# A change to a kernel

A Trainium2 kernel in raw Bass. Each change is traced through the code before it is run; then its result is given, and at the end why.

## The inputs

From the reference program:

~~~python
D_MODEL = 1024
BATCH = 1
SEQ = 256
DEPTH = 2
CHUNK = 64
N_META = 16
N_PAD = CHUNK - N_META
N_MIXERS = 2
RMS_EPS = 1e-6
L2_EPS = 1e-6
GDN_QK_HEADS = 8
GDN_V_HEADS = 16
GDN_HEAD_DIM = 128
GDN_CONV = 4
GDN_KEY_DIM = GDN_QK_HEADS * GDN_HEAD_DIM
GDN_VAL_DIM = GDN_V_HEADS * GDN_HEAD_DIM
GDN_QKV_DIM = 2 * GDN_KEY_DIM + GDN_VAL_DIM
GDN_IN = GDN_QKV_DIM + GDN_VAL_DIM + 2 * GDN_V_HEADS
ML_HEADS = 4
ML_QK_DIM = 128
ML_V_DIM = 256
ML_GATE_CAP = 15.0
ML_QK_TOT = ML_HEADS * ML_QK_DIM
ML_V_TOT = ML_HEADS * ML_V_DIM
ML_IN = 2 * ML_QK_TOT + 2 * ML_V_TOT + 2 * ML_HEADS
FFN_DIM = 2816
FFN_CONV = 3
N_GDN_LAYERS = (DEPTH + 1) // 2
N_ML_LAYERS = DEPTH // 2
CONV_WIDTH = 512
CONV_K = 3
SWA_HEADS = 8
SWA_KV_HEADS = 2
SWA_HEAD_DIM = 64
WINDOW = 128
SWA_BLOCK = 128
GLA_HEADS = 4
GLA_DK = 64
GLA_DV = 128
GLA_GATE_RANK = 16
GLA_GATE_TAU = 16.0
GLA_CHUNK = 64
MLA_HEADS = 4
MLA_Q_RANK = 256
MLA_KV_RANK = 128
MLA_NOPE = 64
MLA_ROPE = 32
MLA_V = 128
MLA_BLOCK = 128
def setup_inputs(seed=0):
    out = dict(first_inputs(seed))
    for name, value in second_inputs(seed + 1).items():
        if name != "x":
            out[name + "_2"] = value
    return out
def setup_inputs(seed=0):
    import zlib
    import numpy as np
    out = dict(_drawn_inputs(seed))
    spreads = {}
    factors = {'ev_sinks_2': 8.0,
     'od_gla_w_gate_2': 3.784,
     'od_gla_b_gate_2': 8.0,
     'od_gla_norm_g_2': 8.0,
     'od_mla_q_norm_g_2': 8.0,
     'od_mla_kv_norm_g_2': 8.0}
    for name, (base, spread) in spreads.items():
        noise = np.random.default_rng([zlib.crc32(name.encode()), seed]).standard_normal(out[name].shape)
        drawn = base * np.exp(spread * noise) if base else spread * noise
        out[name] = __import__('jax').numpy.asarray(drawn.astype(out[name].dtype))
    for name, factor in factors.items():
        out[name] = (out[name] * factor).astype(out[name].dtype)
    return out
~~~

## The kernel

This version passes the check below. Parts that the changes do not touch are left out, as marked.

~~~python
from contextlib import ExitStack
import numpy as np
import concourse.bass as bass
from concourse import mybir
from concourse.alu_op_type import AluOpType as ALU
F32 = mybir.dt.float32
F32R = mybir.dt.float32r
ACT = mybir.ActivationFunctionType
AX = mybir.AxisListType.X
P = 128
D = 1024
KC = D // P
N_META, SEQ = 16, 256
T1 = N_META + SEQ
T2 = SEQ
# ... lines 16 to 34 left out
AHEAD = 3
# ... lines 36 to 91 left out
PHASES = [("gdn_in", "tiles", 48), ("gdn_out", "wide", 16), ("up0", "tiles", 44), ("down0", "wide", 22),
          ("ml_in", "tiles", 25), ("ml_out", "wide", 8), ("up1", "tiles", 44), ("down1", "wide", 22),
          ("ev_in", "tiles", 18), ("ev_out", "wide", 8), ("up2", "tiles", 44), ("down2", "wide", 22),
          ("od_in", "tiles", 17), ("od_out", "wide", 8), ("up3", "tiles", 44), ("down3", "wide", 22)]
# ... lines 96 to 100 left out
COUNT = {n: c for n, _, c in PHASES}
# ... lines 102 to 140 left out
def lay_out(a):
# ... lines 142 to 147 left out
        both = np.stack([gate.reshape(D, FC, P), up.reshape(D, FC, P)], 2).reshape(D, 2 * f)
        return [tile_blocks(both), wide_blocks(down)]
    ev, od = a["ev_w_in_2"][0], a["od_w_in_2"][0]
    heads = np.arange(1536, 2048).reshape(8, 64)
    order = np.concatenate([np.r_[heads[t], heads[t + 4]] for t in range(4)])
    evw = np.concatenate([ev[:, :1536], ev[:, order], ev[:, 2048:]], 1)
    evo = a["ev_w_out_2"][0]
    evo = np.concatenate([evo[:512], evo[order - 1024]], 0)
    kr = od[:, 1936:1968]
    none = np.zeros((D, 48), np.float32)
    odw = np.concatenate([od[:, :1024], od[:, 1040:1936], od[:, 1024:1040], none, kr, none[:, :32]] + [kr[:, SWAP]] * 4, 1)
# ... lines 159 to 184 left out
        both = np.stack([cw[:, :f].reshape(4, FC, P), cw[:, f:].reshape(4, FC, P)], 2).reshape(4, 2 * f)
# ... lines 186 to 214 left out
def build(nc, stream, params, consts, mla, hs_in, out, table):
# ... lines 216 to 240 left out
    big, hf = shared("big", [P, 48, T1], "hf", [P, 48, T1])
# ... lines 242 to 244 left out
    bank = [ctx.enter_context(nc.psum_tensor(f"bank{i}", [P, 512], F32)) for i in range(8)]
# ... lines 246 to 259 left out
    bank_free = sem("bank_free")
# ... lines 261 to 282 left out
    def split_hi(act, n, i=0):
        s = n % SLOTS
        act.wait_ge(block_loaded[s], i * (16 * 8 // SLOTS) + 16 * (n // SLOTS + 1))
        if n >= SLOTS:
            act.wait_ge(block_used, i * 8 + (n - SLOTS + 1))
        nc.scalar.activation(whi[:, s, :], raw[:, s, :], ACT.Copy).then_inc(hi_split, 1)
# ... lines 289 to 292 left out
    def fourth(phase):
        return FIRST_BLOCK[phase] + AHEAD
    def split_all(engine, split, phase, lo=0, count=None):
        b0 = FIRST_BLOCK[phase] + AHEAD + lo
        n = min(count or COUNT[phase] - lo, NBLOCKS - b0)
        if n >= 16:
            with engine.Fori(0, n // 8) as i:
                for j in range(8):
                    split(engine, b0 + j, i)
        for j in range(n // 8 * 8 if n >= 16 else 0, n):
            split(engine, b0 + j)
# ... lines 304 to 308 left out
    def pe_tiles(pe, phase, g0, name, count=None, meanwhile=lambda k: None):
        b0, n = FIRST_BLOCK[phase], count or COUNT[phase]
        T = width(phase)
        mm = nc.tensor.matmul
        for k in range(KC + 1):
            if k < KC:
                w = slice(k * P, (k + 1) * P)
                pe.wait_ge(*S("norm", "act").at(f"{name}_hi{k}"))
                for j in range(AHEAD):
                    o, s = rhs_out(g0 + j, phase), (b0 + j) % SLOTS
                    if k == 0:
                        pe.wait_ge(block_split, b0 + j + 1)
                        pe.wait_ge(bank_free, g0 + j + 1)
                    mm(o, whi[:, s, w], xs[:, k, 0:T], start=(k == 0), stop=False)
                    mm(o, wlo[:, s, w], xs[:, k, 0:T], start=False, stop=False)
            if k:
                meanwhile(k - 1)
                w = slice((k - 1) * P, k * P)
                pe.wait_ge(*S("norm", "dve").at(f"{name}_lo{k - 1}"))
                for j in range(AHEAD):
                    last = mm(rhs_out(g0 + j, phase), whi[:, (b0 + j) % SLOTS, w], xs[:, KC + k - 1, 0:T], start=False, stop=(k == KC))
                    if k == KC:
                        last.then_inc(block_used, 1)
        def tile(j, i=0):
            g = g0 + j
            pe.wait_ge(block_split, i * 8 + (b0 + j + 1))
            pe.wait_ge(bank_free, i * 8 + (g + 1))
            for k in range(KC):
                last = three(rhs_out(g, phase), (b0 + j) % SLOTS, k, xs[:, k, 0:T], xs[:, KC + k, 0:T], k == 0, k == KC - 1)
            last.then_inc(block_used, 1)
        turns = (n - AHEAD) // 8
        with pe.Fori(0, turns) as i:
            for j in range(AHEAD, AHEAD + 8):
                tile(j, i)
        for j in range(AHEAD + turns * 8, n):
            tile(j)
    def width(phase):
        if FIRST_BLOCK[phase] < FIRST_BLOCK["ev_in"]:
            return T1
        return TB if phase in ("up2", "od_in", "up3") else T2
    def rhs_out(g, phase):
        return bank[g % 8][:, 0:width(phase)]
    def wide_done(engine, phase, m):
        if m < 7:
# ... lines 353 to 359 stand in the diff
            at = k if i is None else i * 8 + k
            lo = n + k if i is None else i * 8 + (n + k)
            pe.wait_ge(block_split, (0 if i is None else i * 8) + (b0 + k + 1))
            ready(pe, k, i)
            for m in range(8):
                if k == 0 and i is None:
                    pe.wait_ge(bank_free, g0 + m + 1)
                    bank_ready(pe, (g0 + m) % 8)
# ... lines 368 to 374 stand in the diff
            with pe.Fori(0, 2) as i:
                for k in range(1, 9):
                    rows(k, i)
            for k in range(17, 22):
                rows(k)
        else:
            for k in range(n):
                rows(k)
    def pe_sum(pe, name, g, src, T):
        pe.wait_ge(bank_free, g + 1)
        for m in range(KC):
            pe.wait_ge(*S("norm", "act").at(f"{name}_{m}"))
            last = nc.tensor.matmul(bank[g % 8][:, 0:T], ones, src(m), start=(m == 0), stop=(m == KC - 1))
        last.then_inc(*S("norm", "pe").mark(name))
    def act_scale(act, name, g, dst, T, count, eps):
        act.wait_ge(*S("norm", "pe").at(name))
        nc.scalar.activation(dst, bank[g % 8][:, 0:T], ACT.Ln, bias=eps, scale=1.0 / count).then_inc(bank_free, 1)
        act.wait_ge(bank_free, 8 + g + 1)
        nc.scalar.activation(dst, dst, ACT.Exp, scale=-0.5).then_inc(*S("norm", "act").mark(f"{name}_scale"))
    def pre_pe(pe, name, g):
        pe_sum(pe, name, g, lambda m: sq[:, m, :], T1)
    def pre_act(act, name, g, ready, meanwhile=lambda: None):
        for m in range(KC):
            ready(act, m)
            nc.scalar.activation(sq[:, m, :], hs[:, m, :], ACT.Square).then_inc(*S("norm", "act").mark(f"{name}_{m}"))
        meanwhile()
        act_scale(act, name, g, rs[:, 0, :], T1, D, eps_1)
        pre_act_hi(act, name)
    def pre_dve(dve, name, row):
        dve.wait_ge(*S("norm", "act").at(f"{name}_scale"))
        for m in range(KC):
            nc.vector.scalar_tensor_tensor(y[:, m, :], hs[:, m, :], pv("norm_w", row * KC + m), rs[:, 0, :],
                                           ALU.mult, ALU.mult).then_inc(*S("norm", "dve").mark(f"{name}_x{m}"))
        for m in range(KC):
            dve.wait_ge(*S("norm", "act").at(f"{name}_hi{m}"))
            nc.vector.tensor_tensor(xs[:, KC + m, :], y[:, m, :], xs[:, m, :].bitcast(F32), ALU.subtract
                                    ).then_inc(*S("norm", "dve").mark(f"{name}_lo{m}"))
    def pre_act_hi(act, name):
        for m in range(KC):
            act.wait_ge(*S("norm", "dve").at(f"{name}_x{m}"))
            nc.scalar.activation(xs[:, m, :], y[:, m, :], ACT.Copy).then_inc(*S("norm", "act").mark(f"{name}_hi{m}"))
    def mix_act(act, name, src, n, ready):
        ready(act)
        for k in range(n):
            nc.scalar.activation(hf[:, k, 0:src(k).shape[1]], src(k), ACT.Copy).then_inc(*S("norm", "act").mark(f"{name}_hi{k}"))
    def mix_dve(dve, name, src, n, ready):
        ready(dve)
        for k in range(n):
            T = src(k).shape[1]
# ... lines 424 to 430 stand in the diff
                pe.wait_ge(bank_free, g + 1)
            who, mark, ap = src(m)
            pe.wait_ge(*S("norm", who).at(mark))
            last = nc.tensor.matmul(bank[g % 8][:, 0:T], ones, ap, start=first, stop=last_one)
        if last_one:
            last.then_inc(*S("norm", "pe").mark(name))
    def post_src(name):
# ... lines 438 to 454 stand in the diff
        v = S("norm", "dve")
        def scaled(m):
            dve.wait_ge(*S("norm", "act").at(f"{name}_{m}"))
            nc.vector.tensor_scalar(y[:, m, :], bank[(g - 8 + m) % 8][:, 0:T1], pv("norm_w", row * KC + m), None, ALU.mult).then_inc(bank_free, 1)
        scaled(0)
        for m in range(1, FIRST_SUM):
            dve.wait_ge(*S("norm", "act").at(f"{name}_{m}"))
# ... lines 462 to 470 stand in the diff
        v = S("norm", "dve")
        nc.vector.tensor_tensor(y[:, m, :], y[:, m, :], rs[:, 1, :], ALU.mult).then_inc(*v.mark(f"{name}_y{m}"))
        dve.wait_ge(*v.at(f"{name}_y{m}"))
        nc.vector.tensor_tensor(hs[:, m, :], hs[:, m, :], y[:, m, :], ALU.add).then_inc(*v.mark(f"{name}_h{m}"))
    def pair_sum(dve, name, m, T):
        v = S("norm", "dve")
        dve.wait_ge(*S("norm", "act").at(f"{name}_{m}"))
        nc.vector.tensor_tensor(sq[:, m, 0:T], sq[:, m - 1, 0:T], sq[:, m, 0:T], ALU.add).then_inc(*v.mark(f"{name}_pair{m}"))
    def pairs_in_wave(pe, name, g, T):
        def src(m):
            return "dve", f"{name}_pair{m}", sq[:, m, 0:T]
        def meanwhile(k):
            if k % 2 == 0 and k:
                sums_pe(pe, name, src, g, ((k - 1, k == 2, False),), T)
            if k == KC - 1:
                sums_pe(pe, name, src, g, ((KC - 1, False, True),), T)
        return meanwhile
    def next_dve(dve, post, name, row, phase):
        def lo(m):
            dve.wait_ge(*S("norm", "act").at(f"{name}_hi{m}"))
            nc.vector.scalar_tensor_tensor(xs[:, KC + m, :], hs[:, m, :], pv("norm_w", row * KC + m), xs[:, m, :].bitcast(F32),
                                           ALU.mult, ALU.subtract).then_inc(*S("norm", "dve").mark(f"{name}_lo{m}"))
        for m in range(KC):
            add_y(dve, post, m)
            if m:
                lo(m - 1)
            if m % 2 == 0 and m:
                pair_sum(dve, name, m - 1, T1)
        lo(KC - 1)
        pair_sum(dve, name, KC - 1, T1)
        split_lo(dve, fourth(phase))
    def next_act(act, post, name, row, g, phase):
        for m in range(KC):
            act.wait_ge(*S("norm", "dve").at(f"{post}_h{m}"))
            nc.scalar.activation(xs[:, m, :], hs[:, m, :], ACT.Copy, scale=pv("norm_w", row * KC + m)).then_inc(*S("norm", "act").mark(f"{name}_hi{m}"))
            nc.scalar.activation(sq[:, m, :], hs[:, m, :], ACT.Square).then_inc(*S("norm", "act").mark(f"{name}_{m}"))
            if m == 4:
                split_hi(act, fourth(phase))
# ... lines 509 to 520 left out
    def last_act(act, post, name):
        for m in range(KC):
            act.wait_ge(*S("norm", "dve").at(f"{post}_h{m}"))
            nc.scalar.activation(xs[:, m, 0:T2], X(m), ACT.Copy).then_inc(*S("norm", "act").mark(f"{name}_hi{m}"))
            if m == 4:
                split_hi(act, fourth("ev_in"))
# ... lines 527 to 532 left out
    def conv_rest(dve, steps_, first, tag, tiles, i, taps):
        for tap in range(1, taps):
            for a, (bk, slot, w) in enumerate(tiles):
# ... lines 536 to 539 left out
                if tap == taps - 1 and a == 1:
                    ins.then_inc(bank_free, 2)
# ... lines 542 to 547 left out
    def pairs(engine, pair, steps_=None):
# ... lines 549 to 556 left out
    def ffn_tiles(f, g0, j, i, base):
# ... lines 558 to 564 left out
        return [(bank[(g0 + t + a) % 8], 2 * j + a, w[a]) for a in range(2)]
    TAIL = 4
    w_bias = head_v[:, 0:8]
    def ffn_act(act, f, g0):
        st, v, b0, c0 = S("ffn", "act"), S("ffn", "dve"), FIRST_BLOCK[f"up{f}"], CONV0[f"up{f}"]
        def pair(j, i, base):
            t, ii = base + 2 * j, 0 if i is None else i
            tiles = ffn_tiles(f, g0, j, i, base)
            split_hi(act, b0 + t + TAIL, ii)
            act.wait_ge(conv_taken, ii * 8 + (c0 + t + 2))
            if f < 2:
# ... lines 576 to 578 left out
                split_hi(act, b0 + t + 1 + TAIL, ii)
                act.wait_ge(bank_free, ii * 8 + (8 + g0 + t + 2))
                o = cv[:, 2 * j, :]
                nc.scalar.activation(o, o, ACT.Silu).then_inc(*st.mark(f"silu{f}_{base}_{j}"))
            else:
                for a in range(2):
# ... lines 585 to 587 left out
                    if a == 0:
                        act.wait_ge(*st.at(f"wb{f}_{base}_{j}0", i))
                        nc.scalar.activation(cv[:, 2 * j, 0:T2], tiles[0][0][:, 0:T2], ACT.Silu, bias=wb).then_inc(*st.mark(f"silu{f}_{base}_{j}"))
                        split_hi(act, b0 + t + 1 + TAIL, ii)
        pairs(act, pair, st)
    def ffn_dve(dve, f, g0):
        st, a_, b0 = S("ffn", "dve"), S("ffn", "act"), FIRST_BLOCK[f"up{f}"]
        T = T1 if f < 2 else T2
        dve.wait_ge(*S("norm", "act").at(f"pre{2 * f + 1}_scale" if f < 2 else f"ln{2 * f - 4}v_scale"))
        def pair(j, i, base):
            t, ii = base + 2 * j, 0 if i is None else i
            tiles = ffn_tiles(f, g0, j, i, base)
            def scaled(a):
                dve.wait_ge(block_used, ii * 8 + (b0 + t + a + 1))
                u = tiles[a][0][:, 0:T]
                nc.vector.tensor_tensor(u, u, rs[:, 0, 0:T], ALU.mult).then_inc(*st.mark(f"u{f}_{base}_{j}{a}"))
            scaled(0)
            split_lo(dve, b0 + t + TAIL, ii)
            scaled(1)
# ... lines 607 to 609 left out
            else:
                split_lo(dve, b0 + t + 1 + TAIL, ii)
                dve.wait_ge(*a_.at(f"wb{f}_{base}_{j}1", i))
                nc.vector.scalar_tensor_tensor(cv[:, 2 * j + 1, 0:T2], tiles[1][0][:, 0:T2], w_bias[:, 2 * j + 1:2 * j + 2], cv[:, 2 * j, 0:T2],
                                               ALU.add, ALU.mult).then_inc(bank_free, 2)
        pairs(dve, pair, st)
    def ffn_pool(pool, f, g0):
        st, T = S("ffn", "pool"), T1 if f < 2 else T2
        def pair(j, i, base):
# ... lines 619 to 621 left out
            hi = hf[:, k if i is None else i * 4 + k, 0:T]
            lo = hf[:, FC + k if i is None else i * 4 + (FC + k), 0:T]
# ... lines 624 to 627 left out
            else:
                pool.wait_ge(bank_free, ii * 8 + (8 + g0 + base + 2 * j + 2))
# ... lines 630 to 633 left out
    def ffn_ready(f):
        def ready(pe, k, i):
            c = 8 + CONV0[f"up{f}"] + 2 * (k + 1)
            pe.wait_ge(conv_taken, c if i is None else i * 16 + c)
        return ready
    G, _g = {}, 0
    for name, n in (("pre0", 1), ("gdn_g", 1), ("gdn_in", 32), ("gdn_out", 8), ("post0", 1), ("pre1", 1), ("up0", 44), ("down0", 8),
                    ("post1", 1), ("pre2", 1), ("ml_in", 25), ("ml_out", 8), ("post2", 1), ("pre3", 1), ("up1", 44),
                    ("down1", 8), ("post3", 1),
                    ("ev_in", 18), ("ev_out", 8), ("lm0", 1), ("lv0", 1), ("up2", 44), ("down2", 8), ("lm1", 1), ("lv1", 1),
                    ("od_in", 17), ("od_out", 8), ("lm2", 1), ("lv2", 1), ("up3", 44), ("down3", 8), ("lm3", 1), ("lv3", 1)):
        G[name] = _g
        _g += n
    def used_after(phase):
        return FIRST_BLOCK[phase] + COUNT[phase]
# ... lines 649 to 697 left out
    def gates_pe(pe, name, g, cols, base, width, T, rhs, ready):
        w = pv(base, 0, KC * width).rearrange("p (k n) -> p k n", k=KC)
        for n, (lo, m) in enumerate(cols):
            pe.wait_ge(bank_free, g + n + 1)
            for k in range(KC):
                if n == 0:
                    pe.wait_ge(*ready(k))
                last = nc.tensor.matmul(bank[(g + n) % 8][0:m, 0:T], w[:, k, lo:lo + m], rhs(k), start=(k == 0), stop=(k == KC - 1))
            last.then_inc(*S("gates", "pe").mark(f"{name}{n}"))
    def gdn_gates_act(act):
        g, a_ = G["gdn_g"], S("gdn", "act")
# ... lines 709 to 711 left out
        A(row_x, bank[g % 8][0:GROWS, 0:T1], ACT.Identity, bias=rows("gdn_dt"), scale=rows("gdn_sign")).then_inc(bank_free, 1)
        act.wait_ge(bank_free, 8 + g + 1)
# ... lines 714 to 722 left out
    def gdn_gates_dve(dve):
        v, a_ = S("gdn", "dve"), S("gdn", "act")
# ... lines 725 to 728 left out
    def gdn_squares_pool(pool):
        pl, c0 = S("gdn", "pool"), CONV0["gdn_in"]
# ... lines 731 to 739 left out
    def gdn_in_dve(dve):
        st_, g0, b0 = S("gin", "dve"), G["gdn_in"], FIRST_BLOCK["gdn_in"]
        dve.wait_ge(bank_free, 8 + g0)
        with dve.Fori(0, 4) as i, st_.repeat(4):
            for j in range(4):
                split_lo(dve, b0 + 2 * j + AHEAD, i)
                conv_rest(dve, st_, S("gin", "act"), f"c{j}", gdn_in_tiles(j, i), i, 4)
                split_lo(dve, b0 + 2 * j + AHEAD + 1, i)
    def gdn_in_act(act):
        st_, g0, b0, c0 = S("gin", "act"), G["gdn_in"], FIRST_BLOCK["gdn_in"], CONV0["gdn_in"]
        with act.Fori(0, 4) as i, st_.repeat(4):
            for j in range(4):
                split_hi(act, b0 + 2 * j + AHEAD, i)
# ... lines 753 to 756 left out
                split_hi(act, b0 + 2 * j + AHEAD + 1, i)
                act.wait_ge(bank_free, i * 8 + (8 + g0 + 2 * j + 2))
# ... lines 759 to 761 left out
    def z_pe(pe, j):
        n = Z0 + j
        pe.wait_ge(block_split, n + 1)
        if j < 2:
            pe.wait_ge(bank_free, 8 + G["gdn_in"] + 28)
        else:
            pe.wait_ge(*S("gdn", "act").at(f"z{j - 2}"))
# ... lines 769 to 771 left out
    def z_out_act(act, j):
        act.wait_ge(block_used, Z0 + j + 1)
        nc.scalar.activation(big[:, 32 + j, :], bank[3 + j % 2][:, 0:T1], ACT.Copy).then_inc(*S("gdn", "act").mark(f"z{j}"))
    def gdn_pe(pe):
        m, v, a_, pl = S("gdn", "pe"), S("gdn", "dve"), S("gdn", "act"), S("gdn", "pool")
# ... lines 777 to 779 left out
        pe.wait_ge(bank_free, 8 + G["gdn_out"])
# ... lines 781 to 1065 left out
    def gdn_banks_read(pe, b):
        pe.wait_ge(*S("gdn", "dve").at(f"f{8 + B_OUT.index(b)}"))
    def gdn_act(act):
        m, v, a_, pl = S("gdn", "pe"), S("gdn", "dve"), S("gdn", "act"), S("gdn", "pool")
        A = nc.scalar.activation
        split = lambda j: split_hi(act, Z0 + j + AHEAD)
# ... lines 1072 to 1197 left out
        def row_scale(g):
# ... lines 1199 to 1202 left out
            A(o_row, bank[7][0:GROWS, 0:T1], ACT.Ln, scale=1.0 / GD, bias=con_eps[0:GROWS, 1:2]).then_inc(*a_.mark(f"ln{g}"))
            act.wait_ge(*a_.at(f"ln{g}"))
# ... lines 1205 to 1236 left out
    def gdn_hi(act, k):
        act.wait_ge(*S("gdn", "pe").at(f"P{NSTEP - 1}"))
        act.wait_ge(*S("gdn", "dve").at(f"f{k}"))
        nc.scalar.activation(hf[:, k, :], big[:, 32 + k, :], ACT.Copy).then_inc(*S("norm", "act").mark(f"gdn_hi{k}"))
# ... lines 1241 to 1243 left out
    def gdn_dve(dve):
        m, v, a_, pl = S("gdn", "pe"), S("gdn", "dve"), S("gdn", "act"), S("gdn", "pool")
        tt, ts, stt = nc.vector.tensor_tensor, nc.vector.tensor_scalar, nc.vector.scalar_tensor_tensor
        split = lambda j: split_lo(dve, Z0 + j + AHEAD)
# ... lines 1248 to 1403 left out
    def gdn_scaled(dve, h, b):
        dve.wait_ge(*S("gdn", "pe").at(f"r{h}"))
        dve.wait_ge(*S("gdn", "pool").at(f"x{h}"))
        nc.vector.scalar_tensor_tensor(big[:, 32 + h, :], bank[b][:, 0:T1], pv("gdn_norm"), big[:, 32 + h, :], ALU.mult, ALU.mult
                                       ).then_inc(*S("gdn", "dve").mark(f"f{h}"))
    def gdn_lo(dve, k):
        dve.wait_ge(*S("norm", "act").at(f"gdn_hi{k}"))
        nc.vector.tensor_tensor(hf[:, 16 + k, :], big[:, 32 + k, :], hf[:, k, :].bitcast(F32), ALU.subtract).then_inc(*S("norm", "dve").mark(f"gdn_lo{k}"))
# ... lines 1412 to 1414 left out
    def gdn_pool(pool):
        m, v, a_, pl = S("gdn", "pe"), S("gdn", "dve"), S("gdn", "act"), S("gdn", "pool")
# ... lines 1417 to 1466 left out
    def ml_gates_act(act, split):
        g, s, v = G["ml_in"], S("ml", "act"), S("ml", "dve")
# ... lines 1469 to 1471 left out
        A(f_row, bank[g % 8][32:32 + MH, 0:T1], ACT.Copy).then_inc(bank_free, 1)
# ... lines 1473 to 1487 left out
    def scan(dve, s, tag, src, other, op, T, meanwhile=lambda n: None):
        step, n = 1, 0
        while step < T:
# ... lines 1491 to 1495 left out
            meanwhile(n)
# ... lines 1497 to 1499 left out
    def ml_tile_dve(dve, t, i=0):
        b0, g0 = FIRST_BLOCK["ml_in"], G["ml_in"]
        if t:
            dve.wait_ge(block_used, i * 8 + (b0 + t + 1))
            dst = big[:, t - 1, :] if t < 9 else big[:, i * 8 + (t - 1), :]
            nc.vector.tensor_tensor(dst, bank[(g0 + t) % 8][:, 0:T1], rs[:, 0, :], ALU.mult).then_inc(bank_free, 1)
        split_lo(dve, b0 + t + TAIL, i)
    def ml_gates_dve(dve):
        s, a_ = S("ml", "dve"), S("ml", "act")
        ts, stt, tt = nc.vector.tensor_scalar, nc.vector.scalar_tensor_tensor, nc.vector.tensor_tensor
        dve.wait_ge(*S("norm", "act").at("pre2_scale"))
        dve.wait_ge(bank_free, 8 + G["ml_in"] + 1)
# ... lines 1512 to 1536 left out
    def ml_in_act(act):
        g0, b0, a_ = G["ml_in"], FIRST_BLOCK["ml_in"], S("ml", "act")
        ml_gates_act(act, lambda t: split_hi(act, b0 + t + TAIL))
        for t in range(AHEAD, 17):
            split_hi(act, b0 + t + TAIL)
        for t in range(17, 25):
            split_hi(act, b0 + t + TAIL)
            act.wait_ge(bank_free, 8 + g0 + t + 1)
            nc.scalar.activation(big[:, t - 1, :], big[:, t - 1, :], ACT.Sigmoid).then_inc(*a_.mark("og" if t == 24 else f"og{t}"))
    def ml_pe(pe):
        m, v, a_, pl = S("ml", "pe"), S("ml", "dve"), S("ml", "act"), S("ml", "pool")
        mm = nc.tensor.matmul
        pe.wait_ge(bank_free, 8 + G["ml_out"])
# ... lines 1550 to 1565 left out
        def values(h):
            if h > 1:
                pe.wait_ge(*a_.at(f"ln{h - 2}"))
# ... lines 1569 to 1595 left out
    def ml_act(act):
        m, v, a_ = S("ml", "pe"), S("ml", "dve"), S("ml", "act")
# ... lines 1598 to 1616 left out
        for h in range(MH):
# ... lines 1618 to 1631 left out
            A(rden, bank[3][:, 0:T1], ACT.Ln, bias=eps_1, scale=1.0 / MV).then_inc(*a_.mark(f"ln{h}"))
            act.wait_ge(*a_.at(f"ln{h}"))
            A(rden, rden, ACT.Exp, scale=-0.5).then_inc(*a_.mark(f"rs{h}"))
    def ml_dve(dve):
        m, v, a_ = S("ml", "pe"), S("ml", "dve"), S("ml", "act")
# ... lines 1637 to 1643 left out
            if h:
                dve.wait_ge(*v.at(f"P{h - 1}"))
            for b, (lo, n) in enumerate(JB):
                ts(zbuf[0:n, OFF[b]:OFF[b] + T1 - lo], bank[0][0:n, lo:T1], work[0:n, 2180 + 4 * b + h:2181 + 4 * b + h], 0.0,
                   ALU.subtract, ALU.max).then_inc(*v.mark(f"Z{h}" if b == 2 else f"Z{h}{b}"))
            dve.wait_ge(*m.at(f"S{h}"))
            dve.wait_ge(*a_.at(f"E{h}"))
            if h > 1:
                dve.wait_ge(*m.at(f"n{h - 2}2"))
            tt(pbuf[h % 2][:, 0:416], zbuf[:, 0:416], bank[2][:, 0:416], ALU.mult).then_inc(*v.mark(f"Pa{h}"))
            tt(pbuf[h % 2][0:16, 416:432], zbuf[0:16, 416:432], bank[2][0:16, 416:432], ALU.mult).then_inc(*v.mark(f"P{h}"))
        weights(0)
        for h in range(MH):
            if h + 1 < MH:
                weights(h + 1)
            dve.wait_ge(*a_.at(f"ab{h}"))
            tt(rden, rden, em[h % 2], ALU.max).then_inc(*v.mark(f"den{h}"))
            dve.wait_ge(*v.at(f"den{h}"))
            nc.vector.reciprocal(rden, rden).then_inc(*v.mark(f"r{h}"))
            dve.wait_ge(*v.at(f"r{h}"))
            for d in range(2):
                tt(hh[d], bank[4 + d][:, 0:T1], rden, ALU.mult).then_inc(*v.mark(f"y{h}{d}"))
            if h == 0:
                dve.wait_ge(*a_.at("og"))
            dve.wait_ge(*a_.at(f"rs{h}"))
            for d in range(2):
                stt(hh[d], hh[d], pv("ml_norm", 2 * h + d), rden, ALU.mult, ALU.mult).then_inc(*v.mark(f"w{h}{d}"))
            for d in range(2):
                dve.wait_ge(*v.at(f"w{h}{d}"))
                tt(mix[:, 2 * h + d, :], hh[d], big[:, 16 + 2 * h + d, :], ALU.mult).then_inc(*v.mark(f"o{h}{d}"))
    def ml_pool(pool):
        v, pl = S("ml", "dve"), S("ml", "pool")
        for h in range(MH):
            pool.wait_ge(*v.at(f"P{h}"))
            for b, (lo, n) in enumerate(JB):
                o = pbuf[h % 2][0:n, OFF[b]:OFF[b] + n]
# ... lines 1680 to 1699 stand in the diff
        if phase:
            act.wait_ge(block_used, used_after(PHASE_BEFORE[phase]) - 1)
            nc.scalar.activation(xs[:, 0:KC, T2:TB], alone(beta, 2), ACT.Copy).then_inc(*a_.mark(f"{name}_bhi"))
        for m in range(KC):
            act.wait_ge(*S("norm", "dve").at(f"{name}_c{m}"))
            if phase:
                nc.scalar.activation(xs[:, m, 0:T2], yt(m), ACT.Copy, scale=gain[:, m:m + 1]).then_inc(*a_.mark(f"{name}_hi{m}"))
            nc.scalar.activation(sqt(m), yt(m), ACT.Square).then_inc(*a_.mark(f"{name}v_{m}"))
            if phase and m == 4:
                split_hi(act, fourth(phase))
        act.wait_ge(bank_free, 8 + g + 1)
        act_scale(act, name + "v", g + 1, rs[:, 0, 0:T2], T2, D, eps_ln)
    def ln_dve(dve, n, which, layer, phase, wide, split):
        name, g = f"ln{n}", G[f"lm{n}"]
        st, a_ = S("norm", "dve"), S("norm", "act")
        stt = nc.vector.scalar_tensor_tensor
        gain, beta = (pv(which, (2 * layer + s) * KC, KC) for s in range(2))
        total = rs[:, 1, 0:T2]
        for m in range(KC):
            wide_done(dve, wide, m)
            stt(yt(m), X(m), ALPHA, bank[(g - 8 + m) % 8][:, 0:T2], ALU.mult, ALU.add).then_inc(*st.mark(f"{name}_y{m}"))
            if 1 <= m < YSUM:
                dve.wait_ge(*st.at(f"{name}_y{m}"))
                if m > 1:
                    dve.wait_ge(*st.at(f"{name}_ysum{m - 1}"))
                nc.vector.tensor_tensor(total, yt(0) if m == 1 else total, yt(m), ALU.add).then_inc(*st.mark(f"{name}_ysum{m}"))
            if m == 1:
                nc.vector.memset(w_bias[:, 0:1], 0.0).then_inc(bank_free, 1)
        dve.wait_ge(*st.at(f"{name}_y{KC - 1}"))
        nc.vector.memset(w_bias[:, 0:1], 0.0).then_inc(bank_free, 7)
        if phase:
            dve.wait_ge(*a_.at(f"{name}_bhi"))
            nc.vector.tensor_tensor(xs[:, KC:2 * KC, T2:TB], alone(beta, 2), xs[:, 0:KC, T2:TB].bitcast(F32), ALU.subtract
                                    ).then_inc(*st.mark(f"{name}_blo"))
            split()
        def lo(m):
# ... lines 1736 to 1739 left out
        for m in range(KC):
            stt(yt(m), bank[g % 8][:, 0:T2], -1.0 / D, yt(m), ALU.mult, ALU.add).then_inc(*st.mark(f"{name}_c{m}"))
            if m == KC - 1:
                dve.wait_ge(*st.at(f"{name}_c{m}"))
                nc.vector.memset(w_bias[:, 0:1], 0.0).then_inc(bank_free, 1)
# ... lines 1745 to 1753 left out
    def residual_dve(dve, n, which, layer):
        st = S("norm", "dve")
        dve.wait_ge(*S("norm", "act").at(f"ln{n}v_scale"))
        for m in range(KC):
            nc.vector.scalar_tensor_tensor(yt(m), yt(m), pv(which, 2 * layer * KC + m), rs[:, 0, 0:T2], ALU.mult, ALU.mult
                                           ).then_inc(*st.mark(f"ln{n}_g{m}"))
    def residual_act(act, n, which, layer):
        for m in range(KC):
            act.wait_ge(*S("norm", "dve").at(f"ln{n}_g{m}"))
            nc.scalar.activation(X(m), yt(m), ACT.Identity, bias=pv(which, (2 * layer + 1) * KC + m)).then_inc(*S("norm", "act").mark(f"ln{n}_x{m}"))
    PHASE_BEFORE = {"up2": "ev_out", "od_in": "down2", "up3": "od_out"}
    def ev_in_act(act):
        g0, b0 = G["ev_in"], FIRST_BLOCK["ev_in"]
        for t in range(COUNT["ev_in"]):
            split_hi(act, b0 + t + TAIL)
            act.wait_ge(block_used, b0 + t + 1)
            nc.scalar.activation(big[:, t, 0:T2], bank[(g0 + t) % 8][:, 0:T2], ACT.Copy).then_inc(bank_free, 1)
    OD_KINDS = [(ACT.Identity, 0.125)] * 2 + [(ACT.Identity, 1.0)] * 6 + [(ACT.Silu, 1.0)] * 4 + [(ACT.Identity, 1.0)] * 5
    def od_in_act(act):
        g0, b0, a_, v = G["od_in"], FIRST_BLOCK["od_in"], S("od", "act"), S("od", "dve")
        for t, (fn, scale) in enumerate(OD_KINDS):
            bk, wb = bank[(g0 + t) % 8], w_bias[:, t % 8:t % 8 + 1]
            split_hi(act, b0 + t + TAIL)
# ... lines 1777 to 1779 left out
            nc.scalar.activation(big[:, t, 0:T2], bk[:, 0:T2], fn, scale=scale, bias=wb).then_inc(bank_free, 1)
    def od_in_dve(dve):
        g0, b0, v = G["od_in"], FIRST_BLOCK["od_in"], S("od", "dve")
        dve.wait_ge(*S("norm", "act").at("ln1v_scale"))
        for t in range(COUNT["od_in"]):
            u = bank[(g0 + t) % 8][:, 0:T2]
# ... lines 1786 to 1802 left out
    def attn_pe(pe, ph, units, vtok, meanwhile=lambda n: None):
# ... lines 1804 to 1806 left out
        for n in range(QB):
# ... lines 1808 to 1815 left out
            meanwhile(2 * n)
# ... lines 1817 to 1825 left out
            meanwhile(2 * n + 1)
# ... lines 1827 to 1834 left out
    def attn_act(act, ph, U, sink, slot, meanwhile=lambda n: None):
        m, v, a_ = S(ph, "pe"), S(ph, "dve"), S(ph, "act")
        A = nc.scalar.activation
        for n in range(QB):
# ... lines 1839 to 1847 left out
            meanwhile(2 * n)
# ... lines 1849 to 1852 left out
            meanwhile(2 * n + 1)
# ... lines 1854 to 1856 left out
    def attn_dve(dve, ph, U, scale, mask, sink, meanwhile=lambda n: None):
        m, v, a_ = S(ph, "pe"), S(ph, "dve"), S(ph, "act")
        ts, stt, tt = nc.vector.tensor_scalar, nc.vector.scalar_tensor_tensor, nc.vector.tensor_tensor
        for n in range(QB):
# ... lines 1861 to 1879 left out
            meanwhile(2 * n)
# ... lines 1881 to 1892 left out
            meanwhile(2 * n + 1)
# ... lines 1894 to 1898 left out
    def even_pe(pe):
        m = S("swa", "pe")
        pe.wait_ge(bank_free, 8 + G["ev_out"])
# ... lines 1902 to 1909 left out
    def even_pool(pool):
        pl = S("swa", "pool")
        pool.wait_ge(bank_free, 8 + G["ev_out"])
# ... lines 1913 to 2003 left out
    def odd_pe(pe):
        m, v, a_ = S("gla", "pe"), S("gla", "dve"), S("gla", "act")
        mm = nc.tensor.matmul
        pe.wait_ge(bank_free, 8 + G["od_out"])
# ... lines 2008 to 2030 left out
    def odd_act(act):
        m, a_ = S("gla", "pe"), S("gla", "act")
        A = nc.scalar.activation
        act.wait_ge(bank_free, 8 + G["od_out"])
# ... lines 2035 to 2045 left out
        A(LB, LB, ACT.Ln, bias=1.0).then_inc(*a_.mark("ln"))
# ... lines 2047 to 2060 left out
    def odd_dve(dve):
# ... lines 2062 to 2064 left out
        dve.wait_ge(*a_.at("ln"))
# ... lines 2066 to 2092 left out
    def odd_pool(pool):
        a_, pl = S("gla", "act"), S("gla", "pool")
        pool.wait_ge(bank_free, 8 + G["od_out"])
# ... lines 2096 to 2198 left out
    def mix_ready(name):
        return lambda pe, k, i: pe.wait_ge(*S("norm", "dve").at(f"{name}_lo{k}"))
    def even_done(e):
        e.wait_ge(*S("swa", "pool").at("y3"))
        e.wait_ge(*S("swa", "act").at("out1"))
    def odd_done(e):
        e.wait_ge(*S("gla", "dve").at("o3"))
        e.wait_ge(*S("mla", "act").at("out1"))
    mix1 = lambda k: mix[:, k, :]
    mix2 = lambda k: mix[:, k, 0:T2]
    @block.sync
    def _(sp):
        sp_stream(sp)
        sp_out(sp)
    @block.gpsimd
    def _(pool):
        nc.gpsimd.memset(con_eps[:, 2:3], LN_EPS).then_inc(*S("init", "pool").mark("epsln"))
        nc.gpsimd.memset(con_eps[:, 0:1], RMS_EPS).then_inc(*S("init", "pool").mark("eps"))
        nc.gpsimd.memset(con_eps[:, 1:2], RMS_EPS * GD * L2_EPS).then_inc(*S("init", "pool").mark("epsq"))
        gdn_squares_pool(pool)
        gdn_pool(pool)
        ffn_pool(pool, 0, G["up0"])
        ml_pool(pool)
        ffn_pool(pool, 1, G["up1"])
        even_pool(pool)
        ffn_pool(pool, 2, G["up2"])
        odd_pool(pool)
        ffn_pool(pool, 3, G["up3"])
    @block.scalar
    def _(act):
        act.wait_ge(hs_loaded, 16)
        act.wait_ge(*S("init", "pool").at("epsq"))
        nc.scalar.preload_act_table_set(LN_EXP)
        pre_act(act, "pre0", G["pre0"], lambda act, m: None, lambda: [split_hi(act, n) for n in range(AHEAD)])
        act.wait_ge(loaded, 32)
        gdn_gates_act(act)
        nc.scalar.preload_act_table_set(SILU)
        gdn_in_act(act)
# ... lines 2237 to 2249 stand in the diff
        ml_in_act(act)
# ... lines 2251 to 2263 stand in the diff
        ev_in_act(act)
        nc.scalar.preload_act_table_set(LN_EXP)
        even_act(act)
        mix_act(act, "ev", mix2, 8, even_done)
        split_all(act, split_hi, "ev_out", 1)
        nc.scalar.preload_act_table_set(LN_EXP)
        ln_act(act, 0, "ln_mix", 0, 'up2')
        nc.scalar.preload_act_table_set(SILU)
        ffn_act(act, 2, G["up2"])
        residual_act(act, 0, "ln_mix", 0)
        split_all(act, split_hi, "down2", 1)
        nc.scalar.preload_act_table_set(LN_EXP)
        ln_act(act, 1, "ln_ffn", 0, 'od_in')
        act.wait_ge(block_used, used_after("down2"))
        act.dma_start(MLAW, mla).then_inc(mla_loaded, 16)
        nc.scalar.preload_act_table_set(SILU)
        od_in_act(act)
        residual_act(act, 1, "ln_ffn", 0)
        nc.scalar.preload_act_table_set(LN_EXP)
        odd_act(act)
        mix_act(act, "od", mix2, 8, odd_done)
        split_all(act, split_hi, "od_out", 1)
        nc.scalar.preload_act_table_set(LN_EXP)
        ln_act(act, 2, "ln_mix", 1, 'up3')
        nc.scalar.preload_act_table_set(SILU)
        ffn_act(act, 3, G["up3"])
        residual_act(act, 2, "ln_mix", 1)
        split_all(act, split_hi, "down3", 1)
        nc.scalar.preload_act_table_set(LN_EXP)
        ln_act(act, 3, "ln_ffn", 1, None)
        residual_act(act, 3, "ln_ffn", 1)
    @block.vector
    def _(dve):
        nc.vector.memset(rs[:, 0, 0:1], 0.0).then_inc(bank_free, 8)
        nc.vector.memset(rs[:, 1, 0:1], 0.0).then_inc(conv_taken, 8)
        dve.wait_ge(loaded, 32)
        for n in range(AHEAD):
# ... lines 2301 to 2306 left out
        split_all(dve, split_lo, "gdn_out", 0, COUNT["gdn_out"] - 1)
        post_dve(dve, "post0", G["post0"], 1, lambda: split_lo(dve, used_after("gdn_out") + AHEAD - 1))
        next_dve(dve, "post0", "pre1", 2, "up0")
        ffn_dve(dve, 0, G["up0"])
        split_all(dve, split_lo, "down0", 1, COUNT["down0"] - 2)
        post_dve(dve, "post1", G["post1"], 3, lambda: split_lo(dve, used_after("down0") + AHEAD - 1))
        next_dve(dve, "post1", "pre2", 4, "ml_in")
        ml_gates_dve(dve)
        ml_dve(dve)
        mix_dve(dve, "ml", mix1, 8, lambda e: e.wait_ge(*S("ml", "dve").at("o31")))
        split_all(dve, split_lo, "ml_out", 1, COUNT["ml_out"] - 2)
        post_dve(dve, "post2", G["post2"], 5, lambda: split_lo(dve, used_after("ml_out") + AHEAD - 1))
        next_dve(dve, "post2", "pre3", 6, "up1")
        ffn_dve(dve, 1, G["up1"])
        split_all(dve, split_lo, "down1", 1, COUNT["down1"] - 2)
        post_dve(dve, "post3", G["post3"], 7, lambda: split_lo(dve, used_after("down1") + AHEAD - 1))
        last_dve(dve, "post3", "b2")
        split_all(dve, split_lo, "ev_in", 1, COUNT["ev_in"])
        even_dve(dve)
        mix_dve(dve, "ev", mix2, 8, even_done)
        split_all(dve, split_lo, "ev_out", 1, COUNT["ev_out"] - 2)
        ln_dve(dve, 0, "ln_mix", 0, 'up2', "ev_out", lambda: split_lo(dve, used_after("ev_out") + AHEAD - 1))
        ffn_dve(dve, 2, G["up2"])
        residual_dve(dve, 0, "ln_mix", 0)
        split_all(dve, split_lo, "down2", 1, COUNT["down2"] - 2)
        ln_dve(dve, 1, "ln_ffn", 0, 'od_in', "down2", lambda: split_lo(dve, used_after("down2") + AHEAD - 1))
        od_in_dve(dve)
        odd_dve(dve)
        mix_dve(dve, "od", mix2, 8, odd_done)
        split_all(dve, split_lo, "od_out", 1, COUNT["od_out"] - 2)
        ln_dve(dve, 2, "ln_mix", 1, 'up3', "od_out", lambda: split_lo(dve, used_after("od_out") + AHEAD - 1))
        ffn_dve(dve, 3, G["up3"])
        residual_dve(dve, 2, "ln_mix", 1)
        split_all(dve, split_lo, "down3", 1)
        ln_dve(dve, 3, "ln_ffn", 1, None, "down3", lambda: split_lo(dve, used_after("down3") + AHEAD - 1))
        residual_dve(dve, 3, "ln_ffn", 1)
    @block.tensor
    def _(pe):
        pe.wait_ge(loaded, 32)
        pre_pe(pe, "pre0", G["pre0"])
        gates_pe(pe, "gdn", G["gdn_g"], ((0, GROWS),), "gdn_gates", GROWS, T1, xk, lambda k: S("norm", "dve").at(f"pre0_x{k}"))
        pe_tiles(pe, "gdn_in", G["gdn_in"], "pre0", 32)
# ... lines 2349 to 2379 stand in the diff
    ctx.close()
INPUTS = ["stream", "params", "consts", "mla", "hs"]
def kernel(**inputs):
    import concourse.bacc as bacc
    from concourse.bass_utils import run_bass_kernel_spmd
    table = {}
    for build_number in range(2):
        table["counted"] = build_number == 1
        nc = bacc.Bacc("TRN2", target_bir_lowering=False, num_devices=1)
        aps = [nc.dram_tensor(name, SHAPES[name], F32, kind="ExternalInput").ap() for name in INPUTS]
        out = nc.dram_tensor("y_out", (P, KC * T2), F32, kind="ExternalOutput").ap()
        build(nc, *aps, out, table)
    arrays = lay_out({name: np.asarray(v) for name, v in inputs.items()})
    result = run_bass_kernel_spmd(nc, [arrays], core_ids=[0]).results[0]["y_out"]
    return np.ascontiguousarray(result.reshape(P, KC, T2).transpose(2, 1, 0).reshape(1, T2, D))
~~~

## The check

Each version is built for the chip and then run in the instruction-level simulator with its race detector on. The run must end, and the outputs must be finite and agree with the reference within bounds. A version can fail by a data race, a semaphore race, a deadlock, NaN or inf, wrong values, a read of memory that it has not written, or a refusal by the build. The simulator fills memory that was never written with NaN and refuses most reads of bytes that still belong to an earlier tile.

## Change 1, to the kernel above

~~~diff
--- before.py
+++ after.py
@@ -353,7 +353,7 @@
             engine.wait_ge(*S("wide", "pe").at(f"{phase}_m{m}"))
         else:
             engine.wait_ge(block_used, used_after(phase))
-    def pe_wide(pe, phase, g0, ready, bank_ready=lambda pe, b: None, meanwhile=lambda m: None):
+    def pe_wide(pe, phase, g0, ready, bank_ready=lambda pe, b: None):
         b0, n = FIRST_BLOCK[phase], COUNT[phase]
         T = T1 if b0 < FIRST_BLOCK["ev_in"] else T2
         def rows(k, i=None):
@@ -368,7 +368,6 @@
                 last = three(rhs_out(g0 + m, phase), (b0 + k) % SLOTS, m, hf[:, at, 0:T], hf[:, lo, 0:T], k == 0, k == n - 1)
                 if i is None and k == n - 1 and m < 7:
                     last.then_inc(*S("wide", "pe").mark(f"{phase}_m{m}"))
-                    meanwhile(m)
             last.then_inc(block_used, 1)
         if n == 22:
             rows(0)
@@ -424,7 +423,10 @@
             dve.wait_ge(*S("norm", "act").at(f"{name}_hi{k}"))
             nc.vector.tensor_tensor(hf[:, n + k, 0:T], src(k), hf[:, k, 0:T].bitcast(F32), ALU.subtract
                                     ).then_inc(*S("norm", "dve").mark(f"{name}_lo{k}"))
-    FIRST_SUM = 5
+    FIRST_SUM = 3
+    def keep_clock(pe, g, n):
+        for _ in range(n):
+            nc.tensor.matmul(bank[g % 8][:, 0:T2], hf[:, 0, 0:P], hf[:, 1, 0:T2], start=True, stop=True)
     def sums_pe(pe, name, src, g, parts, T):
         for m, first, last_one in parts:
             if first:
@@ -438,17 +440,15 @@
         def src(m):
             return ("dve", f"{name}_sum{FIRST_SUM - 1}", sq[:, 0, :]) if m == 0 else ("act", f"{name}_{m}", sq[:, m, :])
         return src
-    def post_in_row(pe, name, g):
-        def meanwhile(m):
-            if m == 6:
-                sums_pe(pe, name, post_src(name), g, ((0, True, False), (FIRST_SUM, False, False)), T1)
-        return meanwhile
     def post_pe(pe, name, g):
-        sums_pe(pe, name, post_src(name), g, ((6, False, False), (7, False, True)), T1)
+        sums_pe(pe, name, post_src(name), g, ((3, True, False), (4, False, False), (0, False, False), (5, False, False),
+                                              (6, False, False), (7, False, True)), T1)
+        keep_clock(pe, g + 2, 16)
     def post_act(act, name, g, phase):
         for m in range(KC):
             wide_done(act, phase, m)
             nc.scalar.activation(sq[:, m, :], bank[(g - 8 + m) % 8][:, 0:T1], ACT.Square).then_inc(*S("norm", "act").mark(f"{name}_{m}"))
+        split_hi(act, used_after(phase) + AHEAD - 1)
         act.wait_ge(bank_free, 8 + g)
         act_scale(act, name, g, rs[:, 1, :], T1, D, eps_1)
     def post_dve(dve, name, g, row, split):
@@ -462,9 +462,11 @@
             if m > 1:
                 dve.wait_ge(*v.at(f"{name}_sum{m - 1}"))
             nc.vector.tensor_tensor(sq[:, 0, :], sq[:, 0, :], sq[:, m, :], ALU.add).then_inc(*v.mark(f"{name}_sum{m}"))
-        for m in range(1, KC):
+        for m in range(1, AHEAD + 2):
             scaled(m)
         split()
+        for m in range(AHEAD + 2, KC):
+            scaled(m)
         dve.wait_ge(bank_free, 8 + g)
         dve.wait_ge(*S("norm", "act").at(f"{name}_scale"))
     def add_y(dve, name, m):
@@ -1680,20 +1682,16 @@
                 nc.gpsimd.tensor_tensor(o, o, cn("upto")[0:n, 0:n], ALU.mult).then_inc(*pl.mark(f"P{h}" if b == 2 else f"P{h}{b}"))
     X = lambda k: hs[:, k, N_META:T1]
     yt, sqt = (lambda m: y[:, m, 0:T2]), (lambda m: sq[:, m, 0:T2])
-    YSUM = 4
+    YSUM = 3
     def ln_src(name):
         def src(m):
             return ("dve", f"{name}_ysum{YSUM - 1}", rs[:, 1, 0:T2]) if m == 0 else ("dve", f"{name}_y{m}", yt(m))
         return src
-    def ln_in_row(pe, n):
-        name, g = f"ln{n}", G[f"lm{n}"]
-        def meanwhile(m):
-            if m == 6:
-                sums_pe(pe, name + "m", ln_src(name), g, ((0, True, False), (YSUM, False, False)), T2)
-        return meanwhile
     def ln_pe(pe, n):
         name, g = f"ln{n}", G[f"lm{n}"]
-        sums_pe(pe, name + "m", ln_src(name), g, ((YSUM + 1, False, False), (6, False, False), (7, False, True)), T2)
+        sums_pe(pe, name + "m", ln_src(name), g, ((0, True, False), (3, False, False), (4, False, False), (5, False, False),
+                                                  (6, False, False), (7, False, True)), T2)
+        keep_clock(pe, g + 2, 8)
     def ln_act(act, n, which, layer, phase):
         name, g, a_ = f"ln{n}", G[f"lm{n}"], S("norm", "act")
         gain, beta = (pv(which, (2 * layer + s) * KC, KC) for s in range(2))
@@ -2237,13 +2235,13 @@
         nc.scalar.preload_act_table_set(LN_EXP)
         gdn_act(act)
         gdn_mix_act(act)
-        split_all(act, split_hi, "gdn_out", 0)
+        split_all(act, split_hi, "gdn_out", 0, COUNT["gdn_out"] - 1)
         nc.scalar.preload_act_table_set(LN_EXP)
         post_act(act, "post0", G["post0"], "gdn_out")
         next_act(act, "post0", "pre1", 2, G["pre1"], "up0")
         nc.scalar.preload_act_table_set(SILU)
         ffn_act(act, 0, G["up0"])
-        split_all(act, split_hi, "down0", 1)
+        split_all(act, split_hi, "down0", 1, COUNT["down0"] - 2)
         nc.scalar.preload_act_table_set(LN_EXP)
         post_act(act, "post1", G["post1"], "down0")
         next_act(act, "post1", "pre2", 4, G["pre2"], "ml_in")
@@ -2251,13 +2249,13 @@
         nc.scalar.preload_act_table_set(LN_EXP)
         ml_act(act)
         mix_act(act, "ml", mix1, 8, lambda e: e.wait_ge(*S("ml", "dve").at("o31")))
-        split_all(act, split_hi, "ml_out", 1)
+        split_all(act, split_hi, "ml_out", 1, COUNT["ml_out"] - 2)
         nc.scalar.preload_act_table_set(LN_EXP)
         post_act(act, "post2", G["post2"], "ml_out")
         next_act(act, "post2", "pre3", 6, G["pre3"], "up1")
         nc.scalar.preload_act_table_set(SILU)
         ffn_act(act, 1, G["up1"])
-        split_all(act, split_hi, "down1", 1)
+        split_all(act, split_hi, "down1", 1, COUNT["down1"] - 2)
         nc.scalar.preload_act_table_set(LN_EXP)
         post_act(act, "post3", G["post3"], "down1")
         last_act(act, "post3", "b2")
@@ -2349,31 +2347,31 @@
         gdn_pe(pe)
         in_wave = lambda name: pairs_in_wave(pe, name, G[name], T1)
         ln_wave = lambda n: pairs_in_wave(pe, f"ln{n}v", G[f"lv{n}"], T2)
-        pe_wide(pe, "gdn_out", G["gdn_out"], mix_ready("gdn"), gdn_banks_read, post_in_row(pe, "post0", G["post0"]))
+        pe_wide(pe, "gdn_out", G["gdn_out"], mix_ready("gdn"), gdn_banks_read)
         post_pe(pe, "post0", G["post0"])
         pe_tiles(pe, "up0", G["up0"], "pre1", None, in_wave("pre1"))
-        pe_wide(pe, "down0", G["down0"], ffn_ready(0), meanwhile=post_in_row(pe, "post1", G["post1"]))
+        pe_wide(pe, "down0", G["down0"], ffn_ready(0))
         post_pe(pe, "post1", G["post1"])
         pe_tiles(pe, "ml_in", G["ml_in"], "pre2", None, in_wave("pre2"))
         ml_pe(pe)
-        pe_wide(pe, "ml_out", G["ml_out"], mix_ready("ml"), meanwhile=post_in_row(pe, "post2", G["post2"]))
+        pe_wide(pe, "ml_out", G["ml_out"], mix_ready("ml"))
         post_pe(pe, "post2", G["post2"])
         pe_tiles(pe, "up1", G["up1"], "pre3", None, in_wave("pre3"))
-        pe_wide(pe, "down1", G["down1"], ffn_ready(1), meanwhile=post_in_row(pe, "post3", G["post3"]))
+        pe_wide(pe, "down1", G["down1"], ffn_ready(1))
         post_pe(pe, "post3", G["post3"])
         pe_tiles(pe, "ev_in", G["ev_in"], "b2")
         even_pe(pe)
-        pe_wide(pe, "ev_out", G["ev_out"], mix_ready("ev"), meanwhile=ln_in_row(pe, 0))
+        pe_wide(pe, "ev_out", G["ev_out"], mix_ready("ev"))
         ln_pe(pe, 0)
         pe_tiles(pe, "up2", G["up2"], "ln0", None, ln_wave(0))
-        pe_wide(pe, "down2", G["down2"], ffn_ready(2), meanwhile=ln_in_row(pe, 1))
+        pe_wide(pe, "down2", G["down2"], ffn_ready(2))
         ln_pe(pe, 1)
         pe_tiles(pe, "od_in", G["od_in"], "ln1", None, ln_wave(1))
         odd_pe(pe)
-        pe_wide(pe, "od_out", G["od_out"], mix_ready("od"), meanwhile=ln_in_row(pe, 2))
+        pe_wide(pe, "od_out", G["od_out"], mix_ready("od"))
         ln_pe(pe, 2)
         pe_tiles(pe, "up3", G["up3"], "ln2", None, ln_wave(2))
-        pe_wide(pe, "down3", G["down3"], ffn_ready(3), meanwhile=ln_in_row(pe, 3))
+        pe_wide(pe, "down3", G["down3"], ffn_ready(3))
         ln_pe(pe, 3)
         for k in range(KC):
             ln_wave(3)(k)
~~~

### Trace

**Step 1. The hunks, in order.**
- `pe_wide` loses `meanwhile` and its call after each of the first seven marks of the last row.
- `FIRST_SUM` goes from 5 to 3. New `keep_clock` issues n matmuls into `bank[g % 8][:, 0:T2]`, reading `hf[:, 0, 0:P]` and `hf[:, 1, 0:T2]`.
- `post_in_row` goes. `post_pe` now sums parts 3, 4, 0, 5, 6, 7 into bank `g % 8`, then calls `keep_clock(pe, g + 2, 16)`.
- `post_act` gains a `split_hi` of block `used_after(phase) + AHEAD - 1` after the eight Squares.
- `post_dve` moves `split()` between `scaled(4)` and `scaled(5)`.
- `YSUM` goes from 4 to 3, `ln_in_row` goes, `ln_pe` sums parts 0, 3 to 7 and calls `keep_clock(pe, g + 2, 8)`.
- The ScalarE `split_all` calls for `gdn_out`, `down0`, `ml_out` and `down1` do one block less.
- The TensorE calls drop the `meanwhile` arguments.

**Step 2. Removed callbacks.** Do the removed blocks take a needed wait with them? They held `sums_pe` calls, whose first part waits `pe.wait_ge(bank_free, g + 1)`. That wait now comes with part 3 in `post_pe` and part 0 in `ln_pe`, both marked first. Each part still waits for its own source, and part 7 carries the stop and the mark. Start and stop therefore form one group in bank `g % 8`.

**Step 3. The sums' contents.** With `FIRST_SUM = 3`, VectorE adds squares 1 and 2 into `sq[:, 0, :]`, and the final mark is `{name}_sum2`. `post_src(0)` names `sum{FIRST_SUM - 1}`, which is that mark. Squares 3 to 7 enter separately, so each of the eight squares is counted once. For the layer norm, `YSUM = 3` gives `ysum1` and `ysum2` from y0, y1, y2, and parts 3 to 7 supply the rest.

**Step 4. Block splits.** Does some block go missing or get split twice? For `down0`, lo = 1 and count = 20 give FIRST+4 to FIRST+23, and the later call gives 22+3−1 = FIRST+24. The old count of 21 covered FIRST+4 to FIRST+24. For `gdn_out`, lo = 0 and count = 15 give FIRST+3 to FIRST+17, then FIRST+18. For `ml_out`, count 6 gives FIRST+4 to FIRST+9, then FIRST+10. The sequence is complete, and the order of increments on `hi_split` is unchanged.

**Step 5. Can the later split deadlock?** VectorE's `split()` comes after `scaled(4)`, and ScalarE's `split_hi` comes after Square 7. A Square waits only on `wide_done`, a TensorE mark, never on VectorE's `scaled`. TensorE's last wide row needs blocks up to FIRST+21 of a 22-block phase, all split earlier. The body of `split_lo` is left out, but no printed line makes ScalarE wait for VectorE before its `split_hi`. `act.wait_ge(bank_free, 8 + g)` follows it, so VectorE can pass `split()` and release banks 5 to 7. No cycle appears.

**Step 6. `keep_clock` operands.** Both operands are `hf` slices that the wide phase itself has read with `hf[:, at, 0:T]`, so they were written before. Their widths, 128 and 256, fit one bank in fp32. Later writers of `hf` or the shared `big` come after later TensorE work: `ml_tile_dve` and `ev_in_act`, for instance, wait on `block_used` from later matmuls. The Trainium skill's TensorE page says MATMULs start and complete in program order, so those counts cover the dummies as well.

**Step 7. `keep_clock` destination after a layer norm.** For group number g, bank `(g + 2) % 8` held wide output m = 2, tile g−6. Its reader is the VectorE `stt(yt(m), X(m), ALPHA, bank[(g - 8 + m) % 8]...)` with m = 2, marked `{name}_y2`. Before the dummies, `ln_pe` has waited for `{name}_y7` on the same counted VectorE semaphore. The read of m = 2 is therefore complete, and this use is ordered. The next user of that bank, tile 0 of the following phase, starts with `start=(k == 0)` and overwrites the dummy result.

**Step 8. `keep_clock` destination after a post norm.** Is the same order present here? Bank `(g + 2) % 8` again held wide output 2. It has two readers: ScalarE's `Square` of m = 2, and VectorE's `tensor_scalar(y[:, m, :], bank[(g - 8 + m) % 8]...)` in `scaled(2)`. The ScalarE read is covered, since `post_pe` waits for `{name}_7`.

For the VectorE read, its program order is `scaled(0)`, sum1, sum2, then `scaled(1)`, `scaled(2)`, `scaled(3)`, `scaled(4)`, `split()`, `scaled(5)` to `scaled(7)`. TensorE's only VectorE wait by mark is `{name}_sum2`, issued before `scaled(2)`.

The numeric wait is `bank_free >= g + 1`. With the initial 8, that means g − 7 releases, that is tiles 0 to g−8: only `scaled(0)`. Release of tile g−6 by `scaled(2)` would need `bank_free >= 8 + (g − 6) + 1 = g + 3`. `keep_clock` contains no wait at all.

**Step 9. Could another chain order it?** ScalarE's marks 3 to 7 depend on TensorE's wide marks and on `block_used`, not on `scaled(2)`. The added `split_hi` comes after mark 7. The wait for `g + 3` belongs to `pe_tiles`, where j = 0 waits `bank_free >= g0 + 1` with g0 = g + 2, and that stands after the dummies. So no printed line orders VectorE's read of bank `(g + 2) % 8` before the first dummy write. In time, `scaled(2)` probably runs while ScalarE is still squaring, but that is only timing.

**Step 10. Consequence.** The first occurrence is `post_pe(pe, "post0", ...)`, and posts 1 to 3 repeat it. The PSUM page of the Trainium skill requires a semaphore guard by bank × quadrant between a TensorE write and a VectorE read. Here the bytes themselves coincide: columns 0 to 255 of the bank are read by `scaled(2)` and overwritten by the dummy. If the write came first, `y[:, 2, :]` would take dummy data.

**Step 11. Weighing.** The split reshuffle, the shorter sums and the layer-norm dummies are consistent. The unguarded access is the post-norm dummy write, lacking a wait for `g + 3`. A race detector that looks for ordering through semaphores should report it at post0, ahead of any wrong values, which would need an unlucky schedule. The forecast is a data race on a PSUM bank.

Verdict before the run: it fails with a data race (chance of passing: 7 in 100).

### Result

The version failed with a data race.

~~~text
PsumBankConflict: PSUM bank conflict (core 0): PE WRITE(bank4) and the earlier DVE READ(bank4) both use PSUM bank 4, partitions 0-31, and nothing orders them: the earlier instruction is DVE instruction #413 and engine PE is only synchronized with DVE instructions through #411.
Prior Instruction I-4560 : DVE TensorScalarPtr wait:S[norm_act]>=36 out=[dt.float32@y_set+544:[[2176, 128], [1, 272]]] in=[dt.float32@bank4_set:[[512, 128], [1, 272]], dt.float32@par_set+10:[[1288, 128], [1, 1]]] op0=AluOpType.mult reverse0=False op1=AluOpType.bypass reverse1=False apply_transpose=False is_tensor_scalar_addr=False is_scalar_tensor_tensor=False is_tensor_tensor_scan=False negate_second_output=False  update:S[bank_free]++1
Current Instruction I-9095 :  PE Matmult out=[dt.float32@bank4_set:[[512, 128], [1, 256]]] in=[dt.float32r@hf_set+272:[[13056, 128], [1, 256]], dt.float32r@hf_set:[[13056, 128], [1, 128]]] start_tensor_calc=True stop_tensor_calc=True tile_size=(128, 128) tile_position=(0, 0) 
~~~

## Trying a fix

Step 8 found this. Group 42 is `post0`, so bank4 is `(g + 2) % 8`. DVE #413 writing `y_set+544` is `scaled(2)`; #411 fits `post0_sum2`. The PE write must wait for `bank_free` at `g + 3`; one line in `post_pe` mends all four posts.

~~~diff
--- before.py
+++ after.py
@@ -444,4 +444,5 @@
         sums_pe(pe, name, post_src(name), g, ((3, True, False), (4, False, False), (0, False, False), (5, False, False),
                                               (6, False, False), (7, False, True)), T1)
+        pe.wait_ge(bank_free, g + 3)
         keep_clock(pe, g + 2, 16)
     def post_act(act, name, g, phase):
~~~

Count `g + 3` includes the release by `scaled(2)`, which waits for no sum, so no cycle arises. Further `bank_free` increments within the post come from later VectorE reads, or from `act_scale` behind `bank_free >= 8 + g`, so they follow the counted ones. Layer norms already wait for `y7`. The remaining risk is a hidden fault in the moved splits or in left-out users of `hf`; both look ordered by later TensorE marks, so a pass is likely. Chance of passing: 90 in 100.

The patched version passed the check.

The pass confirms that the race on the bank is gone and that no second fault showed in the simulator; the patched version was not run on a chip. The patch cures the fault: `g + 3` is the exact count that takes in `scaled(2)`. It gives up only the chance for the sixteen fillers to start before that read. The layer norms needed no mending. The left-out users of `hf` were not examined line by line.

## Why change 1 failed

The deciding rule is in the race message and on the Trainium skill's PSUM page: accesses of two engines to one bank × quadrant need an order between them. Before the change there were no filler matmuls, and the later tiles wait on `bank_free` before they write. On a chip the hazard is real too: PSUM does not arbitrate, and late reads would take dummy data (not run).

The trace in hindsight. Step 8 decided it: the sum2 mark and the g + 1 count both stop short of `scaled(2)`.

Step 5 is false in "release banks 5 to 7": `scaled(5)` to `scaled(7)` release outputs 5 to 7, which at g = 42 lie in banks 7, 0 and 1. Step 9 is false for post3 in "j = 0 waits `bank_free >= g0 + 1` with g0 = g + 2": `ev_in` follows post3 directly, so g0 = g + 1 and j = 1 makes the g + 3 wait. Step 7 is false for ln3 in "tile 0 of the following phase": no tile phase follows `ln_pe(pe, 3)`, and the only later sum goes to bank `(g + 1) % 8`. None of these changes the finding.

Step 5 rested partly on the left-out body of `split_lo`; the pass of the patched version shows no deadlock from the reshuffle in the simulator.

To carry over. When filler matmuls are added that write a reused PSUM bank, order them behind the last reader of that bank on each engine that reads it, by the release count that takes in that reader or by a mark at or after it, as `y7` does for the layer norms; a wait for a mark earlier on the reader's queue does not cover it.
